# A change to a kernel

A Trainium2 kernel in raw Bass. Each change is traced through the code before it is run; then its result is given, and at the end why.

## The inputs

From the reference program:

~~~python
D_MODEL = 1024
BATCH = 1
SEQ = 1024
DEPTH = 2
RG_WIDTH = D_MODEL // 2
RG_BLOCKS = 8
RG_BLOCK = RG_WIDTH // RG_BLOCKS
CONV_WIDTH = 4
RG_C = 8.0
GLA_HEADS = 4
GLA_VDIM = D_MODEL // 2
GLA_KDIM = GLA_VDIM // 2
GLA_HK = GLA_KDIM // GLA_HEADS
GLA_HV = GLA_VDIM // GLA_HEADS
GLA_LOWRANK = 16
GLA_GATE_TAU = 16.0
GLA_CHUNK = 64
EVEN_IN = 2 * RG_WIDTH + 2 * GLA_KDIM + 2 * GLA_VDIM + GLA_LOWRANK
MIX_WIDTH = RG_WIDTH + GLA_VDIM
FOX_HEADS = 16
FOX_HD = D_MODEL // FOX_HEADS
FOX_BLOCK = 128
ODD_IN = 4 * D_MODEL + FOX_HEADS
D_FF = 4 * D_MODEL
N_EVEN = (DEPTH + 1) // 2
N_ODD = DEPTH // 2
ALPHA = (2 * DEPTH) ** 0.25
BETA = (8 * DEPTH) ** -0.25
LN_EPS = 1e-5
RMS_EPS = 1e-6
DEPTH_2 = 1
D_MIX = D_MODEL
D_A = D_MIX // 2
D_B = D_MIX - D_A
HEADS_A = 4
HEAD_DIM_A = D_A // HEADS_A
HEADS_B = 8
CHUNK = 128
CONV_B_WIDTH = 31
D_FF_2 = 2816
CONV_F_WIDTH = 3
D_IN = 2 * D_A + 2 * D_B
DEEPNORM_ALPHA = (2.0 * DEPTH_2) ** 0.25
_first_inputs = second_inputs
def setup_inputs(seed=0):
    out = dict(first_inputs(seed))
    for name, value in second_inputs(seed + 1).items():
        if name != "x":
            out[name + "_2"] = value
    return out
def setup_inputs(seed=0):
    import zlib
    import numpy as np
    out = dict(_drawn_inputs(seed))
    spreads = {}
    factors = {'ev_conv_b': 2.803,
     'ev_rg_ba': 44.453,
     'ev_rg_bx': 31.743,
     'ev_gla_w_up': 2.748,
     'ev_gla_b_up': 8.0,
     'ev_gla_norm_g': 6.141,
     'od_b_f': 32.28,
     'od_q_norm_g': 8.0,
     'od_k_norm_g': 8.0,
     'mlp_b1': 3.722,
     'mlp_b2': 2.675,
     'ln1_g_2': 2.69}
    for name, (base, spread) in spreads.items():
        noise = np.random.default_rng([zlib.crc32(name.encode()), seed]).standard_normal(out[name].shape)
        drawn = base * np.exp(spread * noise) if base else spread * noise
        out[name] = __import__('jax').numpy.asarray(drawn.astype(out[name].dtype))
    for name, factor in factors.items():
        out[name] = (out[name] * factor).astype(out[name].dtype)
    return out
~~~

## The kernel

This version passes the check below. Parts that the changes do not touch are left out, as marked.

~~~python
from contextlib import ExitStack, contextmanager
import numpy as np
import concourse.bass as bass
from concourse import mybir
F32 = mybir.dt.float32
F32R = mybir.dt.float32r
ALU = mybir.AluOpType
ACT = mybir.ActivationFunctionType
P = 128
D = 1024
SEQ = 1024
HALF = 512
NK = D // P
# ... lines 14 to 18 left out
D_FF = 4096
FF_GROUP = 256
D_FF2 = 2816
RG = 512
GLA_CHUNK = 64
NEG = -1e30
NA, ND = 2, 4
# ... lines 26 to 28 left out
class Tally:
    def __init__(self, eng, sem, start=0):
        self.eng, self.sem, self.n, self.it, self.per, self.j = eng, sem, start, None, 0, 0
    def enter(self, it, per):
        self.it, self.per, self.j = it, per, 0
# ... lines 34 to 36 left out
        self.it, self.j = None, 0
    def wait_at(self, k):
        v = self.n + self.j + k
        if self.it is None:
            if v > 0:
                self.eng.wait_ge(self.sem, v)
        elif self.per == 0:
            if v > 0:
                self.eng.wait_ge(self.sem, v)
        else:
            assert v > 0, (self.sem, v)
            self.eng.wait_ge(self.sem, self.it * self.per + v)
    def skip(self, k=1):
        self.j += k
        if self.it is None:
            self.n, self.j = self.n + self.j, 0
    def take(self, k=1):
        self.skip(k)
        self.wait_at(0)
# ... lines 56 to 62 left out
def rounds(eng, count, *pairs):
    with eng.Fori(0, count) as it:
        for t, per in pairs:
            (t.t if isinstance(t, Chain) else t).enter(it, per)
        yield it
        for t, per in pairs:
            (t.t if isinstance(t, Chain) else t).leave(count)
# ... lines 70 to 85 left out
class Plan:
# ... lines 87 to 90 left out
        self.after = {}
        self.raw_last = {}
    def add(self, name, count, tiles, items):
        ph = dict(name=name, count=count, tiles=tiles, items=items, I=self.items, W=self.tiles)
        T = len(tiles)
        free, first, raws = [], [], []
# ... lines 97 to 121 left out
        for j, (_, last, slot) in enumerate(tiles):
# ... lines 123 to 140 left out
        for slot, last in last_by_slot.items():
# ... lines 142 to 151 left out
NSLOT, NRAW = 9, 2
def build(nc, A, out):
    ctx = ExitStack()
    with ctx:
        base = 16512
        end = nc.sbuf_usable_end
        def at(name, shape, offset, dt=F32):
            size = int(np.prod(shape[1:])) * 4
            assert offset + size <= end, (name, offset + size, end)
            return nc.alloc_sbuf_tensor_at(name, shape, dt, offset=offset)
        KB = 1024
# ... lines 163 to 166 left out
        PV_W = 768
# ... lines 168 to 173 left out
        PV = small("PV", [P, PV_W])
# ... lines 175 to 192 left out
        scr = {n: o + 8 * KB * (n + 1) for n in range(9)}
        PS = nc.alloc_psum_tensor("PS", [P, 8 * HALF], F32)
        bank = lambda i, w=HALF: PS[:, i * HALF:i * HALF + w]
        sems = {}
        def S(name):
            if name not in sems:
                sems[name] = ctx.enter_context(nc.semaphore(name))
            return sems[name]
        prow = param_rows(A)
        pcol, r = {}, 0
# ... lines 203 to 217 left out
        plan = Plan()
# ... lines 219 to 223 left out
        def tile_m(w, m0_of, width=P):
            if width == P:
                return lambda it, r: [(view3(r, NK), cols(w, m0_of(it)))]
            return lambda it, r: [(r[:, 0:NK * width].rearrange("p (k m) -> p k m", k=NK), cols(w, m0_of(it), width))]
        def tile_row(w, k_of):
            return lambda it, r: [(view3(r, 1), rows2(w, k_of(it), 1, 0, D))]
        def tile_t(w, k0, starts):
            w_ = 256 // len(starts)
            return lambda it, r: [(view3(r, 4)[:, :, i * w_:(i + 1) * w_],
                                   w.rearrange("(k p) m -> p k m", p=P)[:, k0:k0 + 4, bass.ds(s(it), w_)])
                                  for i, s in enumerate(starts)]
        ev_in, ev_out = A["ev_w_in"][0], A["ev_w_out"][0]
        od_in, od_out = A["od_w_in"][0], A["od_w_out"][0]
        def plan_even():
            xr = lambda d: tile_m(ev_in, lambda it: (it + d) * P)
            yr = lambda d: tile_m(ev_in, lambda it: (it + d) * P + RG)
            wo = lambda d: tile_row(ev_out, lambda it: it + d)
            plan.add("rg_first", 1, [(xr(0), 2, 0), (yr(0), 3, 1)], 8)
            plan.add("rg", 3, [(xr(1), 2, 0), (yr(1), 3, 1), (wo(0), 19, 2)], 24)
            plan.add("rg_last", 1, [(wo(3), 15, 0)], 16)
            q0, k0, v0, g0, z0 = 2 * RG, 2 * RG + 256, 2 * RG + 512, 2 * RG + 1024, 2 * RG + 1536
            slot = 0
            for p in range(2):
                I = 0
                tiles = []
                def t(src, last):
                    nonlocal slot
                    tiles.append((src, last, slot % 3))
                    slot += 1
                if p == 0:
                    t(tile_m(ev_in, lambda it: z0, 16), 1)
                    I += 2
                I += 2
                t(tile_m(ev_in, lambda it, p=p: q0 + p * P), I + 1)
                t(tile_m(ev_in, lambda it, p=p: k0 + p * P), I + 3)
# ... lines 259 to 261 left out
                I += 8
                I += 2 + 4 + 8
                t(tile_m(ev_in, lambda it, p=p: g0 + 2 * p * P), I + 1)
                t(tile_m(ev_in, lambda it, p=p: g0 + (2 * p + 1) * P), I + 3)
                I += 4
                t(tile_row(ev_out, lambda it, p=p: 4 + 2 * p), I + 19)
                t(tile_row(ev_out, lambda it, p=p: 5 + 2 * p), I + 35)
                plan.add(f"gla{p}", 1, tiles, I + 36)
# ... lines 270 to 283 stand in the diff
            def tile(name, p, src, last):
                odd_at[name, p] = len(odd_tiles)
                odd_tiles.append((src, last, (len(odd_tiles) + 1) % 4))
            def q_tile(p):
                tile("q", p, tile_m(od_in, lambda it, p=p: p * P), ("od_a", 16 * p + 5))
            def kvg_tiles(p):
                tile("k", p, tile_m(od_in, lambda it, p=p: p * P + D), ("od_a", 16 * p + 9))
                for i in range(2):
# ... lines 292 to 294 left out
            tile("fl", 0, tile_m(od_in, lambda it: 4 * D, 16), ("od_a", 2))
# ... lines 296 to 305 left out
            plan.add("odd", 1, odd_tiles, 0)
        def plan_spatial():
            w_in, w_out = A["w_in_2"], A["w_out_2"]
            v = [(tile_t(w_in, k0, [lambda it, p=p: 512 + p * 256]), 8 * p + 7, 2 * p + k0 // 4)
                 for p in range(2) for k0 in (0, 4)]
            plan.add("sv", 1, v, 16)
            plan.add("mix", 4, [(tile_m(w_in, lambda it: it * P + 1024), 2, 0),
                                (tile_m(w_in, lambda it: it * P + 1536), 3, 1),
                                (tile_m(w_in, lambda it: it * P), 7, 0),
                                (tile_row(w_out, lambda it: it), 23, 2)], 24)
            plan.add("yb", 4, [(tile_row(w_out, lambda it: it + 4), 15, 0)], 16)
        def plan_ffn():
            w = A["w_up_2"]
            tiles = [(tile_m(w, lambda it, m=m: it * 256 + m * P), 4 + m, m) for m in range(2)]
            tiles += [(tile_m(w, lambda it, m=m: it * 256 + m * P + D_FF2), 6 + m, 2 + m) for m in range(2)]
            tiles += [(lambda it, r, t=t: [(view3(r, 2), rows2(A["w_down_2"], it * 2, 2, t * 512, 512))],
                       8 + 8 + 4 * t + 3, 4 + t) for t in range(2)]
            plan.add("ffn", D_FF2 // 256, tiles, 24)
        plan_even()
        plan.claim(range(3, 8))
# ... lines 326 to 329 left out
        plan.claim(range(3, 8))
        plan_ffn()
        PH = plan.phases
        top = scr[8] + 20 * KB
        SQ = [at(f"SQ{i}", [P, HALF], top + 2 * KB * i) for i in range(2)]
        RST = [at(f"RST{i}", [P, HALF], top + (4, 10)[i] * KB) for i in range(2)]
        TU = [at(f"TU{i}", [P, HALF], top + 6 * KB + 2 * KB * i) for i in range(2)]
        XIN = at("XIN", [P, NT, D], scr[3] + 4 * KB)
        PROW = at("PROW", [P, n_ptile, P], scr[3])
        ADR = [at(f"ADR{i}", [P, 2, D], scr[3] + (42 + 8 * i) * KB) for i in range(2)]
# ... lines 340 to 347 stand in the diff
        YO = [at(f"YO{i}", [P, D], scr[8] + 4 * KB * i) for i in range(2)]
        FZ = at("FZ", [P, 4, 2 + HALF + 6], scr[6])
        FY = at("FY", [P, 4, HALF], scr[6] + 9 * KB)
        FH = at("FH", [P, 2, SEQ], scr[6] + 17 * KB, F32R)
        FL = at("FL", [P, 2, SEQ], scr[6] + 25 * KB, F32R)
        e0 = scr[3]
        XR = at("XR", [P, 3 + SEQ], e0)
        XC = at("XC", [P, SEQ], e0 + 5 * KB)
# ... lines 356 to 365 left out
        B = [at(f"B{i}", [P, SEQ], e0 + 4 * KB * i) for i in range(7)]
# ... lines 367 to 379 left out
        d0 = scr[3]
# ... lines 381 to 426 left out
        def _(pe):
            w_ready = Tally(pe, S("w_ready"))
            a_free, d_free = Tally(pe, S("a_free")), Tally(pe, S("d_free"))
# ... lines 430 to 433 left out
            def a_bank():
                b = turn["a"] % NA
                turn["a"] += 1
                a_free.take()
                return b
            def d_bank():
                b = NA + turn["d"] % ND
                turn["d"] += 1
                d_free.take()
                return b
# ... lines 444 to 449 left out
            def w_tile(ph, j):
                w_ready.take()
                s = ph["tiles"][j][2]
                return WH[s], WL[s]
            def half(h):
                return slice(h * HALF, (h + 1) * HALF)
            def u_item(tile, h, width=P, fresh=None):
                b = a_bank()
                parts = []
                for k in range(NK):
                    if fresh is not None:
                        pe.wait_ge(S(f"u_ready{h}"), NK * fresh + k + 1)
                    c = slice(k * width, (k + 1) * width)
                    parts = [(tile[0][:, c], tile[1][:, c], UH[:, k, half(h)], UL[:, k, half(h)])]
                    for wh, wl, xh, xl in parts:
                        pe.matmul(bank(b)[0:width], wh, xh, start=(k == 0), stop=False)
                        pe.matmul(bank(b)[0:width], wh, xl, start=False, stop=False)
                        mm = pe.matmul(bank(b)[0:width], wl, xh, start=False, stop=(k == NK - 1))
                mm.then_inc(done, 1)
# ... lines 469 to 487 left out
            def down(tiles, hh, hl, ready, h):
                for m in range(NK):
                    if m % 4 == 0 and h == 0:
                        tiles.append(w_tile(*ready[m // 4]))
                    t = tiles[m // 4]
                    b = d_bank()
                    three(bank(b), [(t[0][:, k * 512 + (m % 4) * P:k * 512 + (m % 4 + 1) * P],
                                     t[1][:, k * 512 + (m % 4) * P:k * 512 + (m % 4 + 1) * P],
                                     hh[:, k, half(h)], hl[:, k, half(h)]) for k in range(2)])
# ... lines 497 to 503 left out
            def norm_sums(kt, x_of):
                d_free.wait_at(ND)
# ... lines 506 to 511 left out
                for h, b in ((0, 7), (1, 4)):
                    for k in range(kt):
                        sq.take()
                        mm = pe.matmul(bank(b), ONES[:, :], SQ[k % 2][:, :], start=(k == 0), stop=(k == kt - 1))
# ... lines 516 to 526 left out
                    n = h * NK + k
                    t_xt.wait_at(n - 5)
                    for t in range(4):
                        if k == 0 and t == 0:
                            pe.wait_ge(S(f"x_in{h}"), 16)
                        mm = pe.transpose(PS[:, (n % 6) * HALF + t * P:(n % 6) * HALF + (t + 1) * P],
                                          XIN[:, 4 * h + t, k * P:(k + 1) * P], IDENT[:, :])
                    mm.then_inc(S("xt_done"), 1)
# ... lines 535 to 556 stand in the diff
            h_ready = Tally(pe, S("h_ready"), 2)
            xk = lambda k, h: X[:, k, half(h)]
            fresh = 0
            def even():
                m_ready = Tally(pe, S("m_ready"))
                xc_ready = Tally(pe, S("xc_ready"))
                wg_in = Tally(pe, S("wg_in"))
                def xr_yr(ph, fresh=None):
                    t = []
                    for h in range(2):
                        for m in range(2):
                            if h == 0:
                                t.append(w_tile(ph, m))
                            u_item(t[m], h, fresh=fresh if m == 0 else None)
                def gates():
                    wg_in.take(64)
                    for h in range(2):
                        xc_ready.take()
                        for w in (WGA, WGX):
                            b = a_bank()
                            pe.matmul(bank(b), w[:, :], XC[:, half(h)], start=True, stop=True).then_inc(done, 1)
                xr_yr(PH["rg_first"], fresh=0)
                ada_columns([ADSS[:, 2 * D + i * P:2 * D + (i + 1) * P] for i in range(8)],
                            lambda i: slice(16 + i, 17 + i))
                gates()
                pe.wait_ge(S("mod_ready"), 1)
                with rounds(pe, 3, (w_ready, 3), (a_free, 8), (d_free, 16), (m_ready, 1), (xc_ready, 2),
# ... lines 584 to 586 left out
                    out_row(w_tile(PH["rg"], 2), MH, ML)
                    gates()
                    ada_columns([ADRS[:, i * P:(i + 1) * P] for i in range(8)], lambda i: bass.ds(it * 8 + i, 1))
                m_ready.take()
                out_row(w_tile(PH["rg_last"], 0), MH, ML)
                qk = Tally(pe, S("qk_ready"))
                gst = Tally(pe, S("gla_std"))
                for p in range(2):
                    ph = PH[f"gla{p}"]
                    j = 0
                    if p == 0:
# ... lines 598 to 602 left out
                        a_free.wait_at(NA)
# ... lines 604 to 633 left out
                    a_free.wait_at(NA)
                    d_free.wait_at(ND)
# ... lines 636 to 649 left out
                    d_free.wait_at(ND)
                    for hh in range(2):
                        r = slice(64 * hh, 64 * hh + 64)
                        for h in range(2):
# ... lines 654 to 663 left out
                            a_free.wait_at(NA)
# ... lines 665 to 674 left out
            def odd(fresh):
                w0 = PH["odd"]["W"]
                a, af = S("od_a"), S("od_af")
                def odd_tile(name, p):
                    j = odd_at[name, p]
                    pe.wait_ge(S("w_ready"), w0 + j + 1)
                    return WH[(j + 1) % 4], WL[(j + 1) % 4]
                t = odd_tile("fl", 0)
                for h in range(2):
                    for k in range(NK):
                        pe.wait_ge(S(f"u_ready{h}"), NK * fresh + k + 1)
# ... lines 686 to 788 left out
                def out_unit(p, i, banks=(7,)):
# ... lines 790 to 793 left out
                    pe.wait_ge(S("od_b7f"), max(18 * p + 2, 18 * p + 3 + i - len(banks)))
# ... lines 795 to 825 left out
            def spatial(fresh):
# ... lines 827 to 832 left out
                for p in range(2):
                    ta, tb = w_tile(ph, 2 * p), w_tile(ph, 2 * p + 1)
                    for t in range(NT):
                        if p == 0 and t % 4 == 0:
                            pe.wait_ge(S(f"u_ready{t // 4}"), NK * (fresh + 1))
# ... lines 838 to 904 left out
        def _(act):
            gd = Tally(act, S("gemm_done"))
            cen, sq_used, tt = Tally(act, S("cen")), Tally(act, S("sq_used"), -2), Tally(act, S("tt"))
            chain = Chain(act, S("act_chain"))
            mine = Tally(act, S("a_free"), NA)
# ... lines 910 to 912 left out
            def a_bank():
                gd.take()
                turn[0] += 1
                return bank((turn[0] - 1) % NA)
            def settle():
                act.sem_inc(S("act_turn"), 1)
            def free(ins):
                ins.then_inc(S("a_free"), 1)
                mine.skip()
            ada_step = Tally(act, S("ada_step"), 2 * NK)
            ada_row = lambda l, j, k, n: A["ada_w"][l, j].rearrange("(k p) m -> p k m", p=P)[:, k:k + n, :]
            def squares(kt, tile_of, h):
                for k in range(kt):
                    cen.take()
                    sq_used.take()
                    act.activation(SQ[k % 2][:, :], tile_of(k, h), ACT.Square).then_inc(S("sq"), 1)
# ... lines 929 to 951 left out
            act.sem_inc(S("a_free"), NA)
# ... lines 953 to 961 left out
            act.dma_start(WUP[:, :], A["ev_gla_w_up"][0]).then_inc(S("wup_in"), 16)
            act.dma_start(BF[:, :], A["od_b_f"].rearrange("a h -> h a")).then_inc(S("bf_in"), 16)
# ... lines 964 to 973 left out
            act.activation(ll, le, ACT.Ln, bias=1.0).then_inc(S("lam_e"), 1)
# ... lines 975 to 984 left out
            def even():
                lru = Tally(act, S("lru"))
                def ada_rows(it, r):
                    act.dma_start(ADR[r % 2][:, :, :], ada_row(0, 1, 2 * r, 2)[:, :, bass.ds(it * D, D)])\
                        .then_inc(S(f"ada_in{r % 2}"), 16)
                def xr_yr(it):
                    loop = it is not None
                    if loop:
                        ada_step.wait_at(0)
# ... lines 994 to 1006 left out
                def gates(c):
# ... lines 1008 to 1016 left out
                    mine.wait_at(0)
# ... lines 1018 to 1035 left out
                for p in range(2):
                    if p == 0:
                        for h in range(2):
                            free(act.activation(ZL[:, half(h)], a_bank()[0:16], ACT.Copy))
                    for h in range(2):
                        b = a_bank()
                        bu = pv("ev_gla_b_up", p)
                        act.activation(B[0][:, half(h)], b, ACT.Identity, bias=bu)
                        free(act.activation(B[2][:, half(h)], b, ACT.Abs, bias=bu))
                    mine.wait_at(0)
                    chain.done(act.activation(B[2][:, :], B[2][:, :], ACT.Exp, scale=-1.0))
                    act.activation(B[3][:, :], B[2][:, :], ACT.Ln, bias=1.0).then_inc(S("z_ready"), 1)
                    for t, s in ((B[5], 0.125), (B[6], 1.0)):
                        for h in range(2):
                            free(act.activation(t[:, half(h)], a_bank(), ACT.Copy, scale=s))
# ... lines 1051 to 1055 left out
                    for t in range(NT):
                        free(act.activation(VT[:, t, :], a_bank()[:, 0:256], ACT.Copy))
                    gd.skip(14)
                    for i in range(2):
                        for h in range(2):
                            free(act.activation(B[2 + i][:, half(h)], a_bank(), ACT.Silu))
                    for hh in range(2):
                        for h in range(2):
                            n = 4 * p + 2 * hh + h
                            b = a_bank()
                            if hh:
                                act.wait_ge(S("m_ready"), 4 + 4 * p + h + 1)
                            act.activation(OO[h][:, :], b, ACT.Copy)
                            free(act.activation(GSQ[:, :], b, ACT.Square))
                            gsum.take()
                            act.activation(GRS[:, :], bank(6), ACT.Sqrt, bias=EPSR[:, :], scale=1.0 / P)\
                                .then_inc(S("gla_std"), 1)
                            go.take()
                            act.activation(GMH[hh][:, half(h)], OO[h][:, :], ACT.Copy).then_inc(S("gmh"), 1)
# ... lines 1075 to 1107 stand in the diff
                for h in range(2):
                    act.wait_ge(a, h + 1)
                    b = bank(5 + h)
                    act.activation(FC[:, half(h)], b[0:16], ACT.Identity, bias=BF[:, :])
                    act.activation(FE[:, half(h)], b[0:16], ACT.Abs, bias=BF[:, :]).then_inc(af, 1)
                act.wait_ge(af, 2)
                chain.done(act.activation(FE[:, :], FE[:, :], ACT.Exp, scale=-1.0))
                act.activation(FE[:, :], FE[:, :], ACT.Ln, bias=1.0).then_inc(S("fe_ready"), 1)
# ... lines 1116 to 1121 left out
                def evict(p, u):
# ... lines 1123 to 1128 left out
                    elif u % 2 == 0:
# ... lines 1130 to 1135 left out
                        act.activation(QSQ[i % 2][:, :], b, ACT.Square).then_inc(af, 1)
                    else:
                        act.activation(QSQ[(u // 2) % 2][:, :], b, ACT.Sqrt, bias=EPSR[:, :], scale=1.0 / 64)\
# ... lines 1139 to 1148 left out
                def gate(p):
# ... lines 1150 to 1209 left out
            def spatial_loads():
                gd.wait_at(0)
                act.dma_start(WSR[:, :, :], A["w_spatial_2"].rearrange("h t s -> t h s")).then_inc(S("sp_in"), 16)
# ... lines 1213 to 1217 left out
            def spatial():
                act.wait_ge(S("u_ready1"), NK * 5)
                act.dma_start(BS[:, :, :], A["b_spatial_2"].partition_broadcast(P)).then_inc(S("bs_in"), 16)
# ... lines 1221 to 1224 left out
                act.activation(VR[:, :], MV[:, :, 1], ACT.Sqrt, bias=EPSL[:, :]).then_inc(S("va_std"), 1)
# ... lines 1226 to 1261 left out
                with rounds(act, 4, (gd, 16), (sml, 2), (chain_y, 2)) as it:
                    for h in range(2):
# ... lines 1264 to 1266 left out
                        chain_y.done(act.activation(TY[h][:, :], CX[:, bass.ds(it, 1), half(h)]
                                                    .rearrange("p a n -> p (a n)"), ACT.Silu,
                                                    bias=gb("ln_b_b_2"), scale=gb("ln_b_g_2")))
                        if h == 0:
                            gd.wait_at(0)
# ... lines 1272 to 1325 left out
        def _(dve):
            gd = Tally(dve, S("gemm_done"))
            stat, uh, std = Tally(dve, S("stat_done")), Tally(dve, S("uh")), Tally(dve, S("std"))
            af = Tally(dve, S("a_free"), NA)
            mine = Tally(dve, S("d_free"), ND)
            x_ready = Tally(dve, S("x_ready"))
            chain = Chain(dve, S("dve_chain"))
            ada_in, ada_step = [Tally(dve, S(f"ada_in{i}")) for i in range(2)], Tally(dve, S("ada_step"))
# ... lines 1334 to 1336 left out
            def d_bank():
                gd.take()
                turn[0] += 1
                return bank(NA + (turn[0] - 1) % ND)
            def free(ins):
                ins.then_inc(S("d_free"), 1)
                mine.skip()
            def ada_add(out, w, k, signal=None):
                c = CS[:, k:k + 1]
                if k == 0:
                    ins = dve.tensor_scalar(out, w, c, None, ALU.mult)
                else:
                    ins = dve.scalar_tensor_tensor(out=out, in0=w, scalar=c, in1=out, op0=ALU.mult, op1=ALU.add)
                ins.then_inc(S("ada_step"), 1)
                ada_step.take()
                if k == NK - 1:
                    dve.sem_inc(S("ada_sum"), 1)
            def add_x(gate, halves=(0, 1), between=None):
                for h in halves:
                    for m in range(NK):
                        b = d_bank()
                        g = 1.0 if gate is None else MOD[:, gate, 16 + m:17 + m]
                        x = X[:, m, half(h)]
                        free(dve.scalar_tensor_tensor(out=x, in0=b, scalar=g, in1=x, op0=ALU.mult, op1=ALU.add))
                        if between is not None:
                            between(NK * h + m)
            def modulate(ug, ub, first=False):
                def rest(n):
                    h, k = divmod(n, NK)
                    uh.take()
                    dve.tensor_tensor(UL[:, k, half(h)], TU[k % 2][:, :], UH[:, k, half(h)].bitcast(F32),
                                      ALU.subtract).then_inc(S(f"u_ready{h}"), 1)
                    u_done[h].skip()
                for n in range(2 * NK):
                    h, k = divmod(n, NK)
                    x = X[:, k, half(h)]
                    u = lambda: dve.tensor_scalar(TU[k % 2][:, :], x, ug[:, k:k + 1], ub[:, k:k + 1],
                                                  ALU.mult, ALU.add).then_inc(S("tt"), 1)
# ... lines 1375 to 1378 left out
                    else:
                        if n == 6:
                            inverse(1)
                        ins = dve.tensor_tensor(x, x, RST[h][:, :], ALU.mult)
# ... lines 1383 to 1390 left out
            def centre(kt, tile_of, h):
                stat.take()
                for k in range(kt):
                    x = tile_of(k, h)
                    dve.scalar_tensor_tensor(out=x, in0=bank((6, 5)[h]), scalar=-1.0 / (kt * P), in1=x,
                                             op0=ALU.mult, op1=ALU.add).then_inc(S("cen"), 1)
# ... lines 1397 to 1402 left out
            def norm(ug, ub):
                mine.wait_at(0)
# ... lines 1405 to 1411 left out
            def ln_vectors(n, mod, alpha, bias=None, gate=None):
# ... lines 1413 to 1421 left out
                if bias is not None:
                    if gate is not None:
                        tt(t, bias, MOD[:, gate, 16:24], ALU.mult)
                        bias = t
# ... lines 1426 to 1432 left out
            dve.sem_inc(S("d_free"), ND)
            dve.sem_inc(S("h_ready"), 2)
# ... lines 1435 to 1466 left out
            def even():
                rga = Tally(dve, S("rg_a"))
                cch = Chain(dve, S("conv_chain"))
                def conv_and_gates(c):
                    pc = lambda n, j=0: PV[:, bass.ds(c + (pcol[n] + j), 1)]
                    for h in range(2):
# ... lines 1473 to 1476 left out
                        for k in range(2, -1, -1):
                            ins = dve.scalar_tensor_tensor(out=xc, in0=XR[:, k + h * HALF:k + h * HALF + HALF],
# ... lines 1479 to 1485 left out
                def lru():
                    rga.take()
                    cch.done(dve.tensor_tensor(HS[:, :], AA[:, :], AA[:, :], ALU.mult))
                    dve.scalar_tensor_tensor(out=TH[:, :], in0=HS[:, :], scalar=1.0, in1=TH[:, :],
                                             op0=ALU.add, op1=ALU.mult).then_inc(S("lru"), 1)
# ... lines 1491 to 1525 left out
                for p in range(2):
# ... lines 1527 to 1538 left out
                    last = v16(B[1])[:, :, 63:64].broadcast_to([P, 16, GLA_CHUNK])
                    dve.tensor_tensor(v16(B[4]), last, v16(B[1]), ALU.subtract).then_inc(S("gl"), 1)
# ... lines 1541 to 1554 left out
                    for q in range(4):
                        banks = (d_bank(), d_bank())
                        for i in range(4):
                            n = 4 * q + i
                            if n == 15:
                                dve.sem_inc(S("d_free"), 1)
                                mine.skip()
                                break
                            for hh in range(2):
                                r = slice(64 * hh, 64 * hh + 64)
                                ins = dve.scalar_tensor_tensor(
                                    out=STT_[r, n + 1, :], in0=STT_[r, n, :], scalar=DEC[r, n:n + 1],
                                    in1=banks[i % 2][r, (i // 2) * 256 + hh * P:(i // 2) * 256 + (hh + 1) * P],
                                    op0=ALU.mult, op1=ALU.add)
                            if i < 2:
                                chain.done(ins)
                            else:
                                free(ins)
                                mine.wait_at(0)
                    af.skip(8)
                    gd.skip(4)
                    af.take(4)
                    gd.skip(4)
                    for hh in range(2):
                        for h in range(2):
# ... lines 1580 to 1582 left out
                            chain.done(dve.scalar_tensor_tensor(out=OO[h][:, :], in0=OO[h][:, :],
                                                                scalar=pv("ev_gla_norm_g", 2 * p + hh),
                                                                in1=B[2 + hh][:, half(h)], op0=ALU.mult, op1=ALU.mult))
                            dve.tensor_tensor(OO[h][:, :], OO[h][:, :], GRS[:, :], ALU.mult).then_inc(S("gla_o"), 1)
                            gmh.take()
                            dve.tensor_tensor(GML[hh][:, half(h)], OO[h][:, :], GMH[hh][:, half(h)].bitcast(F32),
                                              ALU.subtract).then_inc(S("m_ready"), 1)
                    add_x(0)
# ... lines 1591 to 1614 stand in the diff
                dve.wait_ge(S("fe_ready"), 1)
                chain.done(dve.scalar_tensor_tensor(out=FE[:, :], in0=FC[:, :], scalar=0.0, in1=FE[:, :],
                                                    op0=ALU.min, op1=ALU.subtract))
                dve.tensor_tensor_scan(FC[:, :], ONES[0:16, 0:1].broadcast_to([16, SEQ]), FE[:, :], 0.0,
                                       ALU.mult, ALU.subtract).then_inc(S("fc_ready"), 1)
                af = S("od_af")
                def normalise(p, i):
# ... lines 1622 to 1629 left out
                def remainder(p, e):
                    if p > 7:
                        return
                    r = slice(64 * e, 64 * e + 64)
                    for i, (tl, t, th) in enumerate(((QL, QT, QH), (KL, KT, KH))):
                        dve.wait_ge(S("od_hi"), 4 * p + 2 * e + i + 1)
                        dve.tensor_tensor(tl[r, :], t[r, :], th[r, :].bitcast(F32), ALU.subtract)\
                            .then_inc(S("od_lo"), 1)
                def scores(N):
# ... lines 1639 to 1647 left out
                    dve.tensor_tensor_reduce(out=PR[N % 2][:, 0:w], in0=PS[:, 0:w],
                                             in1=NF[hh][:, 0:w], scale=1.0, scalar=-3.0e38, op0=ALU.add,
# ... lines 1650 to 1676 left out
                def out_unit(p, i, banks=(7,)):
# ... lines 1678 to 1680 left out
                    dve.scalar_tensor_tensor(out=x, in0=bank(banks[i % len(banks)]), scalar=MOD[:, 2, 16 + m:17 + m],
                                             in1=x, op0=ALU.mult, op1=ALU.add).then_inc(S("od_b7f"), 1)
# ... lines 1683 to 1712 left out
            def spatial():
# ... lines 1714 to 1743 left out
                with rounds(dve, 4, (gd, 24), (mine, 16), (af, 8), (smh, 2), (cp, 1),
# ... lines 1745 to 1758 left out
                    for h in range(2):
                        smh.take()
                        dve.tensor_tensor(SML[:, half(h)], TY[h][:, :], SMH[:, half(h)].bitcast(F32),
                                          ALU.subtract).then_inc(S("sm_ready"), 1)
# ... lines 1763 to 1767 left out
                    for k in range(POOL_TAPS, CONV_PAD):
                        ins = dve.scalar_tensor_tensor(out=cx, in0=YB[:, k:k + SEQ], scalar=pc("conv_b_w_2", 4 * k),
# ... lines 1770 to 1772 left out
                    dve.tensor_tensor(cx, cx, CP[:, :], ALU.add).then_inc(S("cx_ready"), 1)
# ... lines 1774 to 1780 left out
                with rounds(dve, 4, (gd, 16), (mine, 16), (smh, 2)) as it:
                    for h in range(2):
                        smh.take()
                        dve.tensor_tensor(SML[:, half(h)], TY[h][:, :], SMH[:, half(h)].bitcast(F32),
                                          ALU.subtract).then_inc(S("sm_ready"), 1)
                    add_x(None)
            def ffn():
# ... lines 1788 to 1793 left out
                with rounds(dve, D_FF2 // 256, (gd, 24), (conv, 8), (mine, 16), (af, 8), (silu, 4), (fh, 4), (fch, 16)) as it:
                    for h in range(2):
                        for m in range(4):
# ... lines 1797 to 1801 left out
                            dve.scalar_tensor_tensor(out=y, in0=FZ[:, m, 0:HALF], scalar=w(0), in1=y,
                                                     op0=ALU.mult, op1=ALU.add).then_inc(S("conv_ready"), 1)
# ... lines 1804 to 1812 left out
                        for m in range(2):
                            fh.take()
                            dve.tensor_tensor(FL[:, m, half(h)], FY[:, m, :], FH[:, m, half(h)].bitcast(F32),
                                              ALU.subtract).then_inc(S("h_ready"), 1)
# ... lines 1817 to 1836 left out
            mine.wait_at(0)
# ... lines 1838 to 1844 left out
        def _(sp):
# ... lines 1846 to 1856 left out
            ada = A["ada_w"][0, 0].rearrange("(k p) m -> p k m", p=P)
            for k in range(NK):
                sp.dma_start(ADS[:, k, :], ada[:, k, 0:2 * D]).then_inc(S(f"ada0_in{k}"), 16)
            ready = S("w_ready")
            for ph in plan.order:
                T = len(ph["tiles"])
                if ph["items"] == 0:
                    for (src, _, slot), (name, v) in zip(ph["tiles"], ph["first"]):
# ... lines 1865 to 1872 left out
                    for j, (src, _, _) in enumerate(ph["tiles"]):
# ... lines 1874 to 1894 left out
        def _(pool):
# ... lines 1896 to 1929 left out
            def scale_x(n):
                for h in range(2):
                    for k in range(NK):
                        uh.take()
                        x = X[:, k, h * HALF:(h + 1) * HALF]
                        pool.tensor_scalar(x, x, vec(f"xg{n}")[:, k:k + 1], vec(f"xb{n}")[:, k:k + 1],
                                           ALU.mult, ALU.add).then_inc(S("x_ready"), 1)
# ... lines 1937 to 1939 left out
            for ph in plan.order:
                T = len(ph["tiles"])
                def split(it):
                    for j, (src, _, slot) in enumerate(ph["tiles"]):
# ... lines 1944 to 1965 left out
                        pool.tensor_tensor(WL[slot][:, 0:n], r[:, 0:n], WH[slot][:, 0:n].bitcast(F32),
                                           ALU.subtract).then_inc(ready, 1)
# ... lines 1968 to 1974 left out
                if ph["count"] > 1:
                    per = [16 * sum(len(t[0](0, RAW[0])) for j, t in enumerate(ph["tiles"]) if j % NRAW == i)
                           for i in range(NRAW)]
                    pairs = [(land[i], per[i]) for i in range(NRAW) if per[i]] + [(hi, T)]
# ... lines 1979 to 2007 left out
~~~

## The check

Each version is built for the chip and then run in the instruction-level simulator with its race detector on. The run must end, and the outputs must be finite and agree with the reference within bounds. A version can fail by a data race, a semaphore race, a deadlock, NaN or inf, wrong values, a read of memory that it has not written, or a refusal by the build. The simulator fills memory that was never written with NaN and refuses most reads of bytes that still belong to an earlier tile.

## Change 1, to the kernel above

~~~diff
--- before.py
+++ after.py
@@ -270,14 +270,13 @@
         def plan_mlp(l):
             w1, w2 = A["mlp_w1"][l], A["mlp_w2"][l]
             tiles = []
-            for q in range(2):
-                for m in range(2):
-                    tiles.append((tile_m(w1, lambda it, q=q, m=m: it * 512 + q * 256 + m * P),
-                                  q * 20 + 2 + m, 4 * q + m))
-                for t in range(2):
+            for i in range(4):
+                tiles.append((tile_m(w1, lambda it, i=i: it * 512 + i * P), 12 + i, i))
+            for t in range(2):
+                for q in range(2):
                     tiles.append((lambda it, r, q=q, t=t: [(view3(r, 2), rows2(w2, it * 4 + q * 2, 2, t * 512, 512))],
-                                  q * 20 + 4 + 8 + 4 * t + 3, 4 * q + 2 + t))
-            plan.add(f"mlp{l}", D_FF // (2 * FF_GROUP), tiles, 40)
+                                  16 + 4 * t + 3, 4 + 2 * t + q))
+            plan.add(f"mlp{l}", D_FF // (2 * FF_GROUP), tiles, 24)
         odd_tiles, odd_at = [], {}
         def plan_odd():
             vg = lambda p: [lambda it, p=p: p * P + 2 * D, lambda it, p=p: p * P + 3 * D]
@@ -340,8 +339,8 @@
         ADRS = at("ADRS", [P, D], top + 6 * KB)
         ADM = [at(f"ADM{i}", [P, 2, 384], a) for i, a in enumerate((scr[8] + 16 * KB, top + 4 * KB))]
         ADMS = at("ADMS", [P, 2, 384], top + 7 * KB)
-        HH = at("HH", [P, 2, SEQ], scr[8], F32R)
-        HL = at("HL", [P, 2, SEQ], scr[8] + 8 * KB, F32R)
+        HH = at("HH", [P, 4, HALF], scr[8], F32R)
+        HL = at("HL", [P, 4, HALF], scr[8] + 8 * KB, F32R)
         ADS = at("ADS", [P, NK, 2 * D], base + 32 * KB)
         ADSS = at("ADSS", [P, 3 * D], scr[3] + 46 * KB)
         ADG = at("ADG", [P, NK, D], scr[3] + 13 * KB)
@@ -535,22 +534,35 @@
             ada_columns([ADSS[:, i * P:(i + 1) * P] for i in range(16)], lambda i: slice(i, i + 1))
             def mlp(l, fresh):
                 ph = PH[f"mlp{l}"]
-                pairs = [(w_ready, 8), (a_free, 8), (d_free, 32), (h_ready, 8)]
+                pairs = [(w_ready, 8), (a_free, 8), (d_free, 16), (h_ready, 8)]
                 if l == 0:
                     pairs.append((ada_sum, 1))
                     pe.wait_ge(S("std"), norms_done[0])
                 with rounds(pe, ph["count"], *pairs) as it:
-                    for q in range(2):
-                        t = []
-                        for h in range(2):
-                            for m in range(2):
-                                if h == 0:
-                                    t.append(w_tile(ph, 4 * q + m))
-                                u_item(t[m], h, fresh=fresh if q == 0 and m == 0 else None)
-                        t = []
-                        for h in range(2):
-                            h_ready.take(2)
-                            down(t, HH, HL, [(ph, 4 * q + 2), (ph, 4 * q + 3)], h)
+                    up, dn = [], []
+                    for h in range(2):
+                        for i in range(4):
+                            if h == 0:
+                                up.append(w_tile(ph, i))
+                            u_item(up[i], h, fresh=fresh if i == 0 else None)
+                        for m in range(0, NK, 2):
+                            banks = [d_bank(), d_bank()]
+                            for q in range(2):
+                                if m == 0:
+                                    h_ready.take(2)
+                                if m % 4 == 0 and h == 0:
+                                    dn.append(w_tile(ph, 4 + m // 2 + q))
+                                t = dn[2 * (m // 4) + q]
+                                for j in range(2):
+                                    o = bank(banks[j])
+                                    for k in range(2):
+                                        c = slice(k * 512 + (m % 4 + j) * P, k * 512 + (m % 4 + j + 1) * P)
+                                        last = q == 1 and k == 1
+                                        pe.matmul(o, t[0][:, c], HH[:, 2 * q + k, :], start=(q + k == 0), stop=False)
+                                        pe.matmul(o, t[0][:, c], HL[:, 2 * q + k, :], start=False, stop=False)
+                                        mm = pe.matmul(o, t[1][:, c], HH[:, 2 * q + k, :], start=False, stop=last)
+                                    if last:
+                                        mm.then_inc(done, 1)
                     if l == 0:
                         ada_columns([ADMS[:, i // 3, (i % 3) * P:(i % 3 + 1) * P] for i in range(6)],
                                     lambda i: bass.ds(it * 3 + (24 * (i // 3) + i % 3), 1))
@@ -1075,33 +1087,32 @@
                     gd.skip(32)
             h_done = Tally(act, S("h_ready"))
             def mlp(l):
-                pairs = [(gd, 40), (mine, 8), (h_done, 8)] + ([(ada_step, 8)] if l == 0 else [])
+                pairs = [(gd, 24), (mine, 8), (h_done, 8)] + ([(ada_step, 8)] if l == 0 else [])
                 with rounds(act, 8, *pairs) as it:
-                    for q in range(2):
-                        for h in range(2):
-                            for m in range(2):
-                                i = 2 * h + m
-                                b = a_bank()
-                                h_done.take()
-                                settle()
-                                r = SQ[i % 2]
-                                b1 = PV[:, bass.ds(it * 4 + (pcol["mlp_b1"] + 32 * l + 2 * q + m), 1)]
-                                free(act.activation(r[:, :], b, ACT.Relu, bias=b1))
-                                mine.wait_at(0)
-                                act.activation(HH[:, m, half(h)], r[:, :], ACT.Square)
-                                act.activation(r[:, :], r[:, :], ACT.Square).then_inc(S("hh_ready"), 1)
-                        if l == 0:
-                            for k in range(4 * q, 4 * q + 4):
-                                if k < 2:
-                                    ada_step.wait_at(0)
-                                else:
-                                    ada_step.take()
-                                act.dma_start(ADM[k % 2][:, :, :],
-                                              A["ada_w"][1].rearrange("j (k p) m -> k p j m", p=P)
-                                              [k, :, :, bass.ds(it * 384, 384)]).then_inc(S(f"ada_in{k % 2}"), 16)
-                            if q:
-                                ada_step.skip(2)
-                        gd.skip(16)
+                    for h in range(2):
+                        for i in range(4):
+                            if l == 0 and h:
+                                act.wait_ge(S("u_ready1"), 2 * NK)
+                                for k in (2 * i, 2 * i + 1):
+                                    if k < 2:
+                                        ada_step.wait_at(0)
+                                    else:
+                                        ada_step.take()
+                                    act.dma_start(ADM[k % 2][:, :, :],
+                                                  A["ada_w"][1].rearrange("j (k p) m -> k p j m", p=P)
+                                                  [k, :, :, bass.ds(it * 384, 384)]).then_inc(S(f"ada_in{k % 2}"), 16)
+                                if i == 3:
+                                    ada_step.skip(2)
+                            b = a_bank()
+                            h_done.take()
+                            settle()
+                            r = SQ[i % 2]
+                            b1 = PV[:, bass.ds(it * 4 + (pcol["mlp_b1"] + 32 * l + i), 1)]
+                            free(act.activation(r[:, :], b, ACT.Relu, bias=b1))
+                            mine.wait_at(0)
+                            act.activation(HH[:, i, :], r[:, :], ACT.Square)
+                            act.activation(r[:, :], r[:, :], ACT.Square).then_inc(S("hh_ready"), 1)
+                        gd.skip(8)
             def odd():
                 a, af = S("od_a"), S("od_af")
                 act.wait_ge(S("bf_in"), 16 * 5)
@@ -1591,24 +1602,19 @@
                     add_x(0)
             hh_ready = Tally(dve, S("hh_ready"))
             def mlp(l, gate):
-                def ada_between(i):
-                    if l == 0 and i % 2 and i < 8:
-                        k = 4 * turn_q[0] + i // 2
-                        ada_in[k % 2].take(16)
-                        ada_add(ADMS[:, :, :], ADM[k % 2][:, :, :], k)
-                turn_q = [0]
                 ada = [(ada_in[0], 64), (ada_in[1], 64), (ada_step, 8)] if l == 0 else []
-                with rounds(dve, 8, (gd, 40), (mine, 32), (hh_ready, 8), *ada) as it:
-                    for q in range(2):
+                with rounds(dve, 8, (gd, 24), (mine, 16), (hh_ready, 8), *ada) as it:
+                    for h in range(2):
                         gd.skip(4)
-                        for h in range(2):
-                            for m in range(2):
-                                hh_ready.take()
-                                dve.tensor_tensor(HL[:, m, half(h)], SQ[(2 * h + m) % 2][:, :],
-                                                  HH[:, m, half(h)].bitcast(F32), ALU.subtract)\
-                                    .then_inc(S("h_ready"), 1)
-                        turn_q[0] = q
-                        add_x(gate, between=ada_between)
+                        for i in range(4):
+                            hh_ready.take()
+                            dve.tensor_tensor(HL[:, i, :], SQ[i % 2][:, :], HH[:, i, :].bitcast(F32),
+                                              ALU.subtract).then_inc(S("h_ready"), 1)
+                            if l == 0 and h:
+                                for k in (2 * i, 2 * i + 1):
+                                    ada_in[k % 2].take(16)
+                                    ada_add(ADMS[:, :, :], ADM[k % 2][:, :, :], k)
+                        add_x(gate, halves=(h,))
                 af.skip(64)
             def odd():
                 WIDE = [sum(1 for j in range(i) if j % NT >= 4) for i in range(129)]
~~~

### Trace

1. The hunks, in order.
- `plan_mlp`: one trip now has four up tiles (slots 0-3) and four down tiles (slots 4-7). New last-use items; 24 items instead of 40.
- `HH`, `HL`: `[P, 2, SEQ]` becomes `[P, 4, HALF]` at the same offsets.
- PE `mlp`: half-major order, pairs of d banks, sums over four hidden blocks. `d_free` per trip goes from 32 to 16.
- ACT `mlp`: `gd` 24. `ADM` loads move to h=1, before `a_bank()`, behind `u_ready1`.
- DVE `mlp`: `gd` 24, `mine` 16. `ada_add` moves next to the `HL` writes; `add_x` runs per half.

2. Tile order and last use. PE items per trip, counted from 0: h=0 up 0-3, down 4-11; h=1 up 12-15, down 16-23. Up tile i is last read at 12+i, which matches `12 + i`. Down tile (t, q) serves m = 4t..4t+3, the last being item 16+4t+3, which matches. The removed code also counted from 0 (`q * 20 + 2 + m`), so the convention holds. PE takes `w_ready` for tiles 0,1,2,3. Then `4 + m // 2 + q` gives 4, 5 at m=0 and 6, 7 at m=4. The plan appends (t0,q0), (t0,q1), (t1,q0), (t1,q1), the same order, and slot equals j throughout. `dn[2 * (m // 4) + q]` is 0, 1 for m=0,2 and 2, 3 for m=4,6. Eight takes match `(w_ready, 8)`.

3. Do the weight indices meet the right hidden blocks? Up tile i covers columns it*512+i*128 and its bias column is `it * 4 + ... + i`. Down tile q holds row blocks it*4+2q+k, multiplied with `HH[:, 2 * q + k, :]`. For it=7, q=1, k=1 the block is 31, the last of 4096/128. The weight slice for m=6, j=1, k=1 is 512+3*128 to 1024, inside the tile. Values agree with the old sum, reordered.

4. PSUM. Two groups are open at once, one in each of two d banks. `start=(q + k == 0)` opens each bank once; q=1 adds without start. The Trainium skill's PSUM page says that a starting matmul clears bits over its own bank only, so the partner's partial sum survives. `stop=last` and `then_inc(done, 1)` fall on the third matmul of q=1, k=1, once per bank, j=0 before j=1, so items finish in m order. DVE takes `gd` per m and `bank(NA + turn % ND)` walks 2,3,4,5. PE walks the same sequence; 16 per trip keeps both at residue 0.

5. Can the paired takes of `d_free` lock? Pair m=0 holds banks 2,3; m=2 holds 4,5; m=4 needs two frees. DVE frees after items 4 and 5, which PE has signalled by then. DVE reaches `add_x` after four `HL` writes, which need only up items 0-3. No cycle. `mine` rises 8 per half, so 16 matches.

6. `HH` is now shared by both halves: can ACT overwrite h=0 values that PE still reads? ACT counts 4 takes, then `gd.skip(8)`, then `a_bank()` waits for gemm_done 13 within the trip. Item 12 is a PE matmul issued after all h=0 down matmuls, and the Trainium skill's TensorE page says MATMULs start and complete in program order. So HH reads are finished. DVE overwrites `HL` only after `hh_ready`, which follows that ACT wait. Next trip's first wait is 25, past item 23. Ordered.

7. `h_ready`. The initial value is 2; PE's tally starts at 2. At h=0, m=0, q=0 PE waits for 4, so HL 0 and 1 are written; q=1 waits for 6. At h=1 it waits for 8 and 10. Trip 1 starts from 10+2. ACT item n waits for n+1, meaning n-1 HL writes, so `SQ[n%2]` from item n-2 has been read. Eight per trip on each side. The wait for q=1 comes inside an open accumulation, but HL 2 and 3 depend only on up items already issued.

8. First-trip loads into `ADM`. ADM[1] lies at top+4 to 7 KiB, over RST[0] and TU[0]; ADMS at top+7 to 10 over TU. Formerly the loads followed the h=1 up items, gated by `u_ready1`. Now they come ahead of them. Could they hit a live TU? `act.wait_ge(S("u_ready1"), 2 * NK)` asks for 16. Even uses fresh=0, values 1-8; the next modulation brings 9-16. The increment sits on the UL subtraction, which reads TU and follows ACT's `uh`. At 16 the last TU reader has completed, and the RST[0] multiplies are earlier still. The call passing `fresh` is left out, but spatial's wait for `NK * 5` fits five modulations. ACT's own share of the modulation precedes `mlp` in its program, so this wait cannot block its own producer.

9. The ADM ring. ACT at i=0 waits at base and loads k=0,1; i=1 takes base+1 and base+2; i=3 takes base+5 and base+6, then skips 2: total 8. DVE at h=1, i adds k=2i, 2i+1 after `hh_ready` of that i. Does ACT i=1 wait for something behind itself? It needs adds 0 and 1, which need ACT's i=0 loads and `hh_ready` of i=0, both issued earlier. i=2 needs adds 2,3 from i=1 likewise. No cycle. Each ADM semaphore has one DMA in flight, because load k waits for add k-2; four times 16 is 64, as paired.

10. `ADMS` reuse. PE reads it in `ada_columns` at trip end; DVE rewrites it at k=0 of the next trip, h=1. That follows hh_ready of item 12, hence gemm_done of a PE matmul after the reads. `ada_sum` rises at k=7 before `add_x` for h=1, so PE's wait is met. The body of `ada_columns` is left out and unchanged.

11. The scratch under HH and HL: 4*512*4 is 8192 bytes each, the old size, ending at scr[8]+16 KiB where ADM[0] begins. New h=0 writes cover all of it before h=1's up items. The norm's visible buffers start at scr[8]+20 KiB, so none is live there. ADR overlaps, but was consumed in even.

12. `add_x(gate, halves=(0,))` writes X earlier than h=1's up work. Up matmuls read UH and UL, not X. DVE has issued the whole modulation by then. The wait on Pool's `x_ready` is not in the printed `add_x`, so it belongs to a left-out line ahead of the loop; the first X write was half 0 before as well.

13. Operands: PE receives `[P,128]` and `[P,512]` SBUF slices into one bank each. ACT writes `HH[:, i, :]` and DVE reads SBUF pairs, all at partition 0. No illegal operand. `af.skip(64)` still equals 8 trips of 8.

14. Weighing: the counts 24, 8, 16, 8, 64 agree on all printed engines, no ordering gap remains, and no wait cycle was found. The riskiest new access is the early ADM[1] load over TU[0], closed by `act.wait_ge(S("u_ready1"), 2 * NK)`; next is the reuse of HH by both halves, closed by `gd.skip(8)` before the next `a_bank()`. The residual risk is in left-out lines that might hold the old item count. The forecast is a pass.

Verdict before the run: it passes the check (chance of passing: 88 in 100).

### Result

The version passed the check. It also gave the right result on a Trainium2 chip.

## Why change 1 passed

A near version failed with a data race:

~~~text
RaceCondition: Single-core race (core 0)
WRITE(ADM1_111) without proper synchronization with prior op READ(TU0_103) which is DVE instruction #467, but this WRITE is only synchronized with DVE instructions through #466. The current op is SDMA packets on HWDGE queue of Activation (qActDynamicHW) engines 0,1,2,3,4,5,6,7,8,9,10,11,12,13,14,15 (#36 on engine 0).
Prior Instruction I-15178 : DVE TensorTensor wait:S[uh]>=31 out=[dt.float32r@UL_51_set+6656:[[8192, 128], [1, 512]]] in=[dt.float32@TU0_103_set:[[512, 128], [1, 512]], dt.float32@UH_50_set+6656:[[8192, 128], [1, 512]]] op=AluOpType.subtract  update:S[u_ready1]++1
[cut]
~~~

From that version to this one:

~~~diff
--- before.py
+++ after.py
@@ -1092,14 +1092,15 @@
                     for h in range(2):
                         for i in range(4):
-                            k = 4 * h + i
-                            if l == 0:
-                                if k < 2:
-                                    ada_step.wait_at(0)
-                                else:
-                                    ada_step.take()
-                                act.dma_start(ADM[k % 2][:, :, :],
-                                              A["ada_w"][1].rearrange("j (k p) m -> k p j m", p=P)
-                                              [k, :, :, bass.ds(it * 384, 384)]).then_inc(S(f"ada_in{k % 2}"), 16)
-                                if k == 7:
+                            if l == 0 and h:
+                                act.wait_ge(S("u_ready1"), 2 * NK)
+                                for k in (2 * i, 2 * i + 1):
+                                    if k < 2:
+                                        ada_step.wait_at(0)
+                                    else:
+                                        ada_step.take()
+                                    act.dma_start(ADM[k % 2][:, :, :],
+                                                  A["ada_w"][1].rearrange("j (k p) m -> k p j m", p=P)
+                                                  [k, :, :, bass.ds(it * 384, 384)]).then_inc(S(f"ada_in{k % 2}"), 16)
+                                if i == 3:
                                     ada_step.skip(2)
                             b = a_bank()
@@ -1610,8 +1611,8 @@
                             dve.tensor_tensor(HL[:, i, :], SQ[i % 2][:, :], HH[:, i, :].bitcast(F32),
                                               ALU.subtract).then_inc(S("h_ready"), 1)
-                            if l == 0:
-                                k = 4 * h + i
-                                ada_in[k % 2].take(16)
-                                ada_add(ADMS[:, :, :], ADM[k % 2][:, :, :], k)
+                            if l == 0 and h:
+                                for k in (2 * i, 2 * i + 1):
+                                    ada_in[k % 2].take(16)
+                                    ada_add(ADMS[:, :, :], ADM[k % 2][:, :, :], k)
                         add_x(gate, halves=(h,))
                 af.skip(64)
~~~

The place most likely to break is the `ADM` loading. `ADM[1]` holds 2 × 384 × 4 = 3072 bytes at `top + 4 * KB`, so it lies over `RST[0]` (`top + 4 * KB`, 2 KiB) and the first 1 KiB of `TU[0]` (`top + 6 * KB`). The modulation before `mlp` still uses both.

The near version issued load k=1 at h=0, i=1. Inside `mlp` ACT had then waited only on a first-half up item, and by the message the load was ordered after DVE only through instruction #466, one short of the half-1 read #467. The message names the pair: the DMA's write of `ADM1_111` against DVE's read of `TU0_103`. Offset 6656 = 6 × 1024 + 512 is k=6, h=1, and that instruction increments `u_ready1`.

This version loads only under `if l == 0 and h:`, behind `act.wait_ge(S("u_ready1"), 2 * NK)`. Sixteen means all eight half-1 subtractions of the second modulation are complete. DVE's `ada_add` moved to h=1 with it, so loads and consumers stay paired.

Before the change, the loads followed four `a_bank()` calls, two on h=1 items: the matmuls of the first (m=0) had waited for the last `u_ready1`, and those of the second followed them on PE. The deciding rule comes from the code and the message: the DMA must be ordered after the completed read.

The shared `HH` is safe too: `gd.skip(8)` makes the next `a_bank()` wait for a later matmul, and the Trainium skill says MATMULs complete in program order.

The trace in hindsight. The forecast was right. Step 8 decided it: it asked whether the early load could hit a live `TU` and closed it with `u_ready1` at 16, the very ordering the near version lacked. Recounts agree: 24 items, waits 4, 6, 8, 10 on `h_ready`, eight `ada_step` per trip, `HH` 8192 bytes. Step 8 inferred the `fresh` value from `NK * 5`, step 10 rested on the unseen `ada_columns` body, and step 12 left `x_ready` to an unprinted line. The run settles those three for the simulator; the separate chip run gave the right result.

To carry over. When a prefetch into scratch that overlaps older buffers is moved earlier or regrouped, find the last reader of those bytes and check that the issuing engine waits on that reader's completion, including for the second half.
